# A change to a kernel

A Trainium2 kernel in Tile. Each change is traced through the code before it is run; then its result is given, and at the end why.

## The inputs

From the reference program:

~~~python
D_MODEL = 1024
BATCH = 1
SEQ = 256
DEPTH = 2
N_MIXERS = 4
EPS = 1e-6
Q_BLOCK = 128
CHUNK = 128
MLA_HEADS = 8
MLA_NOPE = 128
MLA_ROPE = 64
MLA_V = 128
MLA_Q_LORA = 384
MLA_KV_LORA = 256
ROPE_THETA = 10000.0
DIFF_HEADS = 8
DIFF_HD = D_MODEL // (2 * DIFF_HEADS)
MLSTM_HEADS = 8
MLSTM_QK = D_MODEL // 2 // MLSTM_HEADS
MLSTM_V = D_MODEL // MLSTM_HEADS
RET_HEADS = D_MODEL // 256
RET_QK = 256
RET_V = 2 * D_MODEL // RET_HEADS
FFN_HIDDEN = 2816
CONV_W = 3
DEPTH_2 = 1
HEAD_DIM = 64
MOBA_HEADS = 8
MOBA_BLOCK = 256
MOBA_TOPK = 3
DSA_HEADS = 8
DSA_MAX_TOPK = 256
IDX_HEADS = 8
IDX_DIM = 64
N_GROUPS = 4
EXPERTS_PER_GROUP = 8
N_EXPERTS = N_GROUPS * EXPERTS_PER_GROUP
EXPERT_TOPK = 2
EXPERT_FF = 512
DISPATCH_BLOCK = 256
Q_CHUNK = 128
RMS_EPS = 1e-6
NEG = -1e30
MOBA_WIDTH = MOBA_HEADS * HEAD_DIM
DSA_WIDTH = DSA_HEADS * HEAD_DIM
IDX_SCALE = (IDX_HEADS * IDX_DIM) ** -0.5
IN_COLS = sum(IN_SIZES)
SPLIT_POINTS = tuple(int(v) for v in np.cumsum(IN_SIZES)[:-1])
def setup_inputs(seed=0):
    out = dict(first_inputs(seed))
    for name, value in second_inputs(seed + 1).items():
        if name != "x":
            out[name + "_2"] = value
    return out
def setup_inputs(seed=0):
    import zlib
    import numpy as np
    out = dict(_drawn_inputs(seed))
    spreads = {}
    factors = {'ffn_conv_b': 3.262,
     'diff_subln_g': 3.859,
     'g_mix_2': 4.96,
     'g_ffn_2': 4.033,
     'b_group_2': 8.0,
     'b_expert_2': 8.0,
     'g_final_2': 2.836}
    for name, (base, spread) in spreads.items():
        noise = np.random.default_rng([zlib.crc32(name.encode()), seed]).standard_normal(out[name].shape)
        drawn = base * np.exp(spread * noise) if base else spread * noise
        out[name] = __import__('jax').numpy.asarray(drawn.astype(out[name].dtype))
    for name, factor in factors.items():
        out[name] = (out[name] * factor).astype(out[name].dtype)
    return out
~~~

## The kernel

This version passes the check below. Parts that the changes do not touch are left out, as marked.

~~~python
import itertools
import math
from contextlib import ExitStack, contextmanager
import numpy as np
import concourse.bass as bass
import concourse.tile as tile
from concourse import mybir
from concourse._compat import with_exitstack
FT = mybir.dt.float32
FR = mybir.dt.float32r
BF = mybir.dt.bfloat16
I32 = mybir.dt.int32
U32 = mybir.dt.uint32
AF = mybir.ActivationFunctionType
OP = mybir.AluOpType
# ... lines 16 to 19 left out
T = 256
# ... lines 21 to 47 left out
class Net:
# ... lines 49 to 65 left out
    def ps(self, shape=(512,)):
        return self.t(self.pp, (512,), FT, "ps", 8)
# ... lines 68 to 73 left out
    def wload(self, src, shape):
# ... lines 75 to 83 left out
        self.nc.sync.dma_start(v, src)
# ... lines 85 to 87 left out
    def wsplit(self, raw, n, *where, eng=None):
# ... lines 89 to 96 left out
        self.nc.scalar.activation(v(hi), raw, AF.Copy)
# ... lines 98 to 104 left out
    def bcast(self, pool, src, n=D, tag="gb"):
        t = self.t(pool, (n,), FT, tag, 1)
        self.nc.sync.dma_start(t, src.partition_broadcast(128))
# ... lines 108 to 123 left out
    def rsqrt(self, ssq, n):
        v = self.nc.vector
        x, q, y, t = [self.small(n) for _ in range(4)]
        self.nc.scalar.activation(q, ssq, AF.Sqrt, scale=1.0 / 128, bias=self.eps)
# ... lines 128 to 136 left out
    def root(self, s):
        self.nc.scalar.activation(s[:, 4:5], s[:, 1:2], AF.Sqrt, bias=s[:, 2:3])
        self.nc.vector.tensor_scalar(s[:, 3:4], s[:, 1:2], s[:, 2:3], -0.5, op0=OP.add, op1=OP.mult)
    def rstd_end(self, s, rooted=False):
        v = self.nc.vector
        x, q, y, t = [s[:, i:i + 1] for i in range(3, 7)]
        if not rooted:
            self.root(s)
        v.reciprocal(y, q)
        v.scalar_tensor_tensor(t, y, y, x, op0=OP.mult, op1=OP.mult)
        v.scalar_tensor_tensor(y, t, 1.5, y, op0=OP.add, op1=OP.mult)
        return y
    def square(self, p, s, i, j=None):
        j = self.t(self.dp, (512,), BF, "junk", 1) if j is None else j
        self.nc.scalar.activation(j, p, AF.Square, scale=1.0 / 32.0, accum_out=s[:, i:i + 1])
    def table(self, f, src=None):
        return self.nc.scalar.activation(self.small(1), self.eps if src is None else src, f)
# ... lines 154 to 162 left out
    def evac(self, ps, hi, lo):
        a = self.nc.scalar.activation(hi, ps, AF.Copy)
        d = self.nc.vector.tensor_sub(lo, ps, hi.bitcast(FT))
        return a.ins, d.ins
    def transposed(self, y, n, hi, lo, b):
        for k0 in range(0, n, 4):
# ... lines 169 to 173 left out
            sl = lambda x: x[:, k0:k0 + m, b * 128:(b + 1) * 128]
            x = self.evac(pv, sl(hi), sl(lo))
# ... lines 176 to 178 left out
    def gain(self, src, eng=None):
        self.gp = self.t(self.dp, (D,), FT, "gain", 1)
        (eng or self.nc.scalar).dma_start(self.gp, src.partition_broadcast(128))
    def halves(self, x):
        return [x[:, :512], x[:, 512:]]
    def gained(self, b, eng):
        w = [self.t(self.np, (512,), FT, f"nu{n}", 2) for n in range(2)]
        for n in range(2):
            if eng[n]:
                sl = slice(n * 512, (n + 1) * 512)
                x = eng[n].tensor_mul(w[n], self.h[:, b, sl], self.gp[:, sl])
                if eng[n] is self.nc.gpsimd:
                    self.pool_ins = x
        return w
# ... lines 193 to 201 left out
    def spun(self, w, r):
        self.nc.vector.tensor_scalar(w[0], w[0], r, None, op0=OP.mult)
        self.nc.scalar.activation(w[1], w[1], AF.Copy, scale=r)
# ... lines 205 to 208 left out
    def hi(self, q, xT, b, i):
        return self.nc.scalar.activation(xT[0][:, 4 * i:4 * i + 4, b * 128:(b + 1) * 128], q[i], AF.Copy)
    def lo(self, q, xT, b, i):
        sl = lambda x: x[:, 4 * i:4 * i + 4, b * 128:(b + 1) * 128]
        return self.nc.vector.tensor_sub(sl(xT[1]), q[i], sl(xT[0]).bitcast(FT))
# ... lines 214 to 216 left out
        self.after = [x.ins for x in (self.pool_ins, a, d)]
    def first(self, gnext):
        nc = self.nc
        xT = self.xt()
        with self.phase("np") as self.np, self.ordered():
            self.table(AF.Sqrt)
            s = [self.small(8) for _ in range(2)]
            w, dg = [], []
            for b in range(2):
                for i, p in enumerate(self.halves(self.h[:, b])):
                    self.square(p, s[b], i)
                self.rstd_begin(s[b])
                dg.append(self.diag(self.rstd_end(s[b])))
                w.append(self.gained(b, ((nc.gpsimd, nc.gpsimd), (nc.vector, nc.vector))[b]))
# ... lines 231 to 235 left out
    def finish(self, accs, g, gnext, work, steady=True):
        nc, v, h = self.nc, self.nc.vector, self.h
        sl = [slice(0, 512), slice(512, 1024)]
# ... lines 239 to 241 left out
        self.table(AF.Sqrt, self.positive)
        work(0)
        work(1)
        with self.ordered():
            sa, sh, u = [[self.small(8) for _ in range(2)] for _ in range(2)] + [[[None, None], [None, None]]]
            def mul(b, n):
                u[b][n] = self.t(self.np, (512,), FT, f"nu{n}", 2)
                v.tensor_mul(u[b][n], accs[b][n], g[:, sl[n]])
            def add(b, r, n):
                v.scalar_tensor_tensor(h[:, b, sl[n]], u[b][n], r, h[:, b, sl[n]], op0=OP.mult, op1=OP.add)
            self.square(accs[0][0], sa[0], 0)
            mul(0, 0)
            self.rstd_begin(sa[0])
            self.square(accs[0][1], sa[0], 1)
            mul(0, 1)
            self.root(sa[0])
            r3 = self.rstd_end(sa[0], True)
            for n in range(2):
                add(0, r3, n)
            for n in range(2):
                self.square(h[:, 0, sl[n]], sh[0], n)
            w0 = self.gained(0, (nc.gpsimd, nc.gpsimd))
            mul(1, 0)
            self.rstd_begin(sh[0])
            self.root(sh[0])
            for n in range(2):
                self.square(accs[1][n], sa[1], n)
            q0 = self.turned(w0, self.diag(self.rstd_end(sh[0], True)))
            self.rstd_begin(sa[1])
            mul(1, 1)
            self.root(sa[1])
            r2 = self.rstd_end(sa[1], True)
            xT = self.xt()
            for i in range(2):
# ... lines 276 to 278 left out
                self.square(h[:, 1, sl[i]], sh[1], i)
            w1 = self.gained(1, (nc.gpsimd, nc.gpsimd))
# ... lines 281 to 286 left out
            self.root(sh[1])
            q1 = spin(w1, self.rstd_end(sh[1], True))
# ... lines 289 to 306 left out
    def out_mm(self, ks, bs=(0, 1), ns=(0, 1)):
        aT, _, pieces, accs, done = self.o
        ks = list(ks)
        if not accs:
            accs.extend(self.acc() for _ in range(2))
        for b in bs:
            for n in ns:
                for k in ks:
                    a = [x[:, k, b * 128:(b + 1) * 128] for x in aT]
                    self.mm3(accs[b][n], a, [x[:, n * 512:(n + 1) * 512] for x in pieces[k]], k == 0, k == 7)
# ... lines 317 to 333 left out
    def to_ffn(self, gpost, gnext, pool=None):
        g = self.bcast(pool, gpost) if pool else None
        def end():
            gb = g or self.bcast(self.np, gpost)
            return lambda accs, work: self.finish(accs, gb, gnext, work)
# ... lines 339 to 377 left out
    def zeroed(self, tag):
# ... lines 379 to 381 left out
        for j in range(2):
            r = slice(64 * (1 - j), 64 * (1 - j) + 64)
# ... lines 384 to 386 left out
    def rope_split(self, ps, out):
        v = self.nc.vector
        u = self.A((T,), "ru")
        def put(w):
            v.tensor_add(u, u, w)
            for j, (hi, lo) in enumerate(out):
                r = slice(64 * j, 64 * j + 64) if len(out) > 1 else slice(0, 128)
                self.nc.scalar.activation(hi[r], u[r], AF.Copy)
                v.tensor_sub(lo[r], u[r], hi[r].bitcast(FT))
        return self.rope_from(ps, u, True, put)
    def rope_from(self, ps, out, later=False, put=None):
# ... lines 398 to 400 left out
        nc.scalar.activation(u, ps, AF.Copy)
        for q in range(4):
            a, b = 32 * q, 32 * (q ^ 1)
            nc.scalar.activation(w[a:a + 32], ps[b:b + 32], AF.Copy)
        nc.gpsimd.tensor_mul(u, u, self.cos)
        nc.gpsimd.tensor_mul(w, w, self.sin)
        if put:
            return lambda: put(w)
# ... lines 409 to 411 left out
    def mla_begin(self):
# ... lines 413 to 416 left out
        for j in range(4):
            for t, name, n in zip(self.lat_w, ("mla_w_dq", "mla_w_dkv"), (384, 320)):
# ... lines 419 to 424 left out
    def mla_split(self, j, *where):
        out = []
        for i, n in ((0, 768), (1, 640)):
            raw = self.lat_w[i][:, j * n:(j + 1) * n]
            hi, lo = where[i] if len(where) > i else self.pair(n)
            self.nc.scalar.activation(hi, raw, AF.Copy)
# ... lines 431 to 433 left out
    def mla(self, xT):
# ... lines 435 to 440 left out
        with self.phase("mla") as self.ap:
# ... lines 442 to 444 left out
            accs = [self.acc() for _ in range(2)]
            def latent(b, js):
                for j in js:
                    for kk in range(2):
                        k = 2 * j + kk
                        a = [x[:, k, b * 128:(b + 1) * 128] for x in xT]
                        for i, n in ((0, 384), (1, 320)):
                            self.mm3(accs[b][i][:, :n], a, [x[:, kk * n:(kk + 1) * n] for x in self.lat[j][i]], k == 0, k == 7)
# ... lines 453 to 470 left out
            def normed(b):
                v = nc.vector
                aq, ak = accs[b]
                s, x, q, y1, t = [self.small(2) for _ in range(5)]
                y = ys[:, b]
                nc.scalar.activation(y[:, 384:640], ak[:, :256], AF.Square, accum_out=s[:, 1:2], scale=math.sqrt(384 / 256))
                nc.scalar.activation(y[:, :384], aq[:, :384], AF.Square, accum_out=s[:, 0:1])
                nc.scalar.activation(q, s, AF.Sqrt, scale=1.0 / 384.0, bias=self.eps)
# ... lines 479 to 485 left out
                for z in range(2):
                    nc.scalar.activation(y[:, 640 + 64 * z:704 + 64 * z], ak[:, 256:320], AF.Copy)
# ... lines 488 to 504 left out
            with self.settled():
                self.table(AF.Exp)
# ... lines 507 to 522 left out
            scale = 192 ** -0.5
            oT = self.xt()
            cur = {}
            def project(hd, _):
                q, pr, jj = hd // 4, hd // 2 % 2, hd % 2
                tv = tq[q][:, :2304].rearrange("p (k h c) -> p k h c", k=3, h=4)
                if jj == 0:
                    with self.settled():
                        wr = self.wsplit(tv[:, :, 2 * pr:2 * pr + 2, 128:], 384, self.ap, "r", 1)
                        cur["nope"] = self.wsplit(tv[:, :, 2 * pr:2 * pr + 2, :128], 768)
# ... lines 533 to 546 left out
            def scores(hd, st):
                qn, qr = st
                sc = self.ps().rearrange("p (b k) -> p b k", b=2)
                for b in range(2):
                    bs = slice(b * 128, (b + 1) * 128)
# ... lines 552 to 555 left out
                nc.vector.tensor_scalar(mx, mx, -scale, None, op0=OP.mult)
                pb = A((2, T), "P", bufs=2)
                sm = self.small(2)
                for b in range(2):
                    nc.scalar.activation(pb[:, b], sc[:, b], AF.Exp, scale=scale, bias=mx[:, b:b + 1], accum_out=sm[:, b:b + 1])
# ... lines 561 to 577 left out
    def att_T(self, pr, split=False):
        pt = self.ps().rearrange("p (k q) -> p k q", k=2)
        for b in range(2):
            for kb in range(2):
                self.nc.tensor.transpose(pt[:, kb, b * 128:(b + 1) * 128], pr[b][:, kb * 128:(kb + 1) * 128], self.ident)
        if split:
            pT = self.pair(2 * T, self.ap, "PT", 2)
            self.evac(pt.rearrange("p k q -> p (k q)"), *pT)
            return [x.rearrange("p (k q) -> p k q", k=2) for x in pT]
        pT = self.A((2, T), "PT", bufs=2)
        self.nc.scalar.activation(pT, pt, AF.Copy)
        return pT
    def bproj(self, out, w, xT, sl=slice(0, T), ks=range(8)):
        for k in ks:
            self.mm3(out[:, sl], [x[:, k * 128:(k + 1) * 128] for x in w], [x[:, k, sl] for x in xT], k == 0, k == 7)
# ... lines 593 to 629 left out
    def diff(self, xT):
        nc, ins, A = self.nc, self.ins, self.A
        wq = ins["diff_w_qkv"][0].rearrange("(k p) n -> p k n", p=128)
        scale = 0.125
        with self.phase("lag") as lag:
            end = self.to_ffn(ins["norm_g"][1, 1], ins["g_mix_2"][0], lag)
            self.diff_heads(xT, wq, scale, lag)
            return self.proj_out(end, 5)
    def diff_heads(self, xT, wq, scale, lag):
        nc, ins, A = self.nc, self.ins, self.A
        with self.phase("diff") as self.ap:
# ... lines 641 to 656 left out
            def project(hd, _):
# ... lines 658 to 664 left out
                nc.scalar.activation(kp, p, AF.Copy)
# ... lines 666 to 668 left out
                nc.scalar.activation(qq, p, AF.Copy)
                bias = A((2, T), "bias", bufs=2)
                with self.settled():
                    nc.gpsimd.tensor_scalar(bias, self.const(C_DIST, 512).rearrange("p (b k) -> p b k", b=2), -(2.0 ** -(hd + 1)) / scale, None, op0=OP.mult)
                return qq, kp, bias
            def weigh(hd, st):
# ... lines 675 to 677 left out
                for b in range(2):
                    for j in range(2):
                        r = slice(64 * j, 64 * j + 64)
                        nc.tensor.matmul(sc2[j][:, b], qq[r, b * 128:(b + 1) * 128], kp[r], start=True, stop=True)
                for b in range(2):
# ... lines 683 to 685 left out
                    for j in range(2):
                        nc.vector.tensor_tensor_reduce(out=s[:, j], in0=sc[j], in1=bias[:, b], scale=1.0, scalar=-3e38, op0=OP.add, op1=OP.max, accum_out=mx[:, j:j + 1])
                    nc.vector.tensor_scalar(mx, mx, -scale, None, op0=OP.mult)
                    for j in range(2):
                        nc.scalar.activation(s[:, j], s[:, j], AF.Exp, scale=scale, bias=mx[:, j:j + 1], accum_out=sm[:, j:j + 1])
# ... lines 691 to 701 left out
            def values(hd, pT):
# ... lines 703 to 710 left out
                nc.scalar.activation(o[:, :, hd - g], po, AF.Copy)
                for b in range(2):
                    j = self.t(self.dp, (512,), BF, "junk", 1)
# ... lines 714 to 721 left out
            def put(p, at):
                hi, lo = [at(x) for x in oT]
                a = nc.scalar.activation(hi, p, AF.Copy, scale=sg)
                d = nc.vector.scalar_tensor_tensor(lo, p, sg, hi.bitcast(FT), op0=OP.mult, op1=OP.subtract)
                return a.ins, d.ins
            def turn(g):
                if g == 0:
                    oT[:] = self.xt()
                o, n = cur[g][0], group[g][1]
                for b in range(2):
                    p = self.ps()
                    for hh in range(n):
                        nc.tensor.transpose(p[:, hh * 128:(hh + 1) * 128], o[:, b, hh], self.ident)
                    self.after = put(p[:, :n * 128].rearrange("p (h t) -> p h t", h=n), lambda x: x[:, g:g + n, b * 128:(b + 1) * 128])
            st, pT = {}, {}
            for t in range(8):
# ... lines 738 to 747 left out
                if t == 6:
                    turn(0)
# ... lines 750 to 757 left out
            with self.ordered():
                pa = weigh(7, st[7])
                self.table(AF.Sqrt, self.positive)
# ... lines 761 to 770 left out
                turn(3)
                normed(6)
                mm(2)
                turn(6)
                self.out_mm((3, 4, 5, 6, 7), (0,))
    def masked_scores(self, q, kp, mask):
        nc, A = self.nc, self.A
        scale = 0.125
        seg = (slice(0, 128), slice(128, 384))
        mx, sm, rc = self.small(4), self.small(4), self.small(4)
        ss = []
        half = lambda x, j: x[64 * j:64 * j + 64]
        scs = [self.ps() for _ in range(2)]
        for b in range(2):
            for j in range(2):
                nc.tensor.matmul(scs[j][:, seg[b]], half(q, j)[:, b * 128:(b + 1) * 128], half(kp, j)[:, :128 * (b + 1)], start=True, stop=True)
        for j in range(2):
            sc = scs[j]
            s = A((384,), "hs", bufs=4)
            for b in range(2):
                nc.vector.tensor_tensor_reduce(out=s[:, seg[b]], in0=sc[:, seg[b]], in1=mask[:, seg[b]], scale=1.0, scalar=-3e38, op0=OP.add, op1=OP.max, accum_out=mx[:, 2 * j + b:2 * j + b + 1])
            ss.append(s)
        nc.vector.tensor_scalar(mx, mx, -scale, None, op0=OP.mult)
        for j in range(2):
            for b in range(2):
                i = 2 * j + b
                nc.scalar.activation(ss[j][:, seg[b]], ss[j][:, seg[b]], AF.Exp, scale=scale, bias=mx[:, i:i + 1], accum_out=sm[:, i:i + 1])
# ... lines 798 to 803 left out
    def masked_T(self, ss):
        out = []
        for s in ss:
            pt = self.ps()
            for i in range(3):
                self.nc.tensor.transpose(pt[:, i * 128:(i + 1) * 128], s[:, i * 128:(i + 1) * 128], self.ident)
            pT = self.A((384,), "hpT", bufs=3)
            self.nc.scalar.activation(pT, pt[:, :384], AF.Copy)
            out.append(pT)
        return out
    def masked_values(self, pTs, v, pr, oT):
        po = self.ps()
        for j in range(2):
            cs = slice((2 * pr + j) * 64, (2 * pr + j + 1) * 64)
            r = slice(64 * j, 64 * j + 64)
            self.nc.tensor.matmul(po[r, 0:256], v[:, 0, cs], pTs[j][:, 0:256], start=True, stop=False)
            self.nc.tensor.matmul(po[r, 128:256], v[:, 1, cs], pTs[j][:, 256:384], start=False, stop=True)
# ... lines 821 to 837 left out
    def hyb_heads(self, xT, oTs):
        nc, A, load = self.nc, self.A, self.hyb_load
        wi = self.ins["w_in_2"][0].rearrange("(k p) n -> p k n", p=128)
        with self.phase("hatt") as self.ap:
# ... lines 842 to 853 left out
            def value_proj(c):
                v = A((2, 512), "hv", bufs=2)
# ... lines 856 to 871 left out
            for a, b, c, d in ((0, 72, 0, 72), (72, 128, 8, 64)):
                nc.scalar.activation(cols(hi)[:, :, a:b], tw[:, :, c:d], AF.Copy)
# ... lines 874 to 877 left out
            nc.scalar.activation(wiT[64:72], p[64:72], AF.Copy, scale=IDX_SCALE)
            ki = A((T,), "ki")
            kraw = A((T,), "iacc", bufs=2)
            for z in range(2):
                nc.scalar.activation(kraw[64 * z:64 * z + 64], p[0:64], AF.Copy)
# ... lines 883 to 886 left out
            def index_weights():
# ... lines 888 to 890 left out
                nc.scalar.activation(wiv.rearrange("p b h -> p (b h)"), p[:, :16], AF.Copy)
            mask = A((384,), "dmask")
            cau = self.const(C_CAU, 384)
            def index(b, sums):
                nk = 128 * (b + 1)
                ms = mask[:, 0:128] if b == 0 else mask[:, 128:384]
                cs = cau[:, 0:128] if b == 0 else cau[:, 128:384]
                ac = A((T,), "iacc", bufs=2)[:, :nk]
                m = 512 // nk
                for h0 in range(0, 8, 2 * m):
                    rows = [slice(64 * j, 64 * j + 64) for j in range(2)]
# ... lines 902 to 906 left out
                    for rl, p in zip(rls, pj):
# ... lines 908 to 915 left out
                nc.vector.tensor_add(ac, ac, cs)
                def select(r):
# ... lines 918 to 924 left out
                    nc.vector.tensor_add(ms, ac, cs)
# ... lines 926 to 954 left out
            def gate(m, z):
                def go():
                    if (m, z) == (0, 0):
                        self.gates_load(0)
                    if z == 0:
                        self.pg.append(self.ps().rearrange("p (z t) -> p z t", z=2))
                    self.bproj(self.pg[m][:, z], self.chunk(self.tg[z], 512, m), xT)
                return go
# ... lines 963 to 965 left out
    def gates_load(self, half):
        nc, w = self.nc, lambda n: self.ins[n + "_2"][0]
        self.tg = [self.hyb_load(3656 + z * 1024 + half * 512, 512) for z in range(2)]
        tpp = self.t(self.wp, (4096,), FT, "w", self.NW)
        self.tp = [tpp[:, z * 2048:(z + 1) * 2048] for z in range(2)]
        for z, n in enumerate(("w_proj_a", "w_proj_b")):
            nc.sync.dma_start(self.tp[z].rearrange("p (k n) -> p k n", k=4), w(n)[:, half * 512:(half + 1) * 512].rearrange("(k p) n -> p k n", p=128))
    def hyb_gates(self, xT, oTs, mixT):
        nc, A = self.nc, self.A
        with self.phase("hout") as self.ap:
            for half in range(2):
                if half:
                    self.gates_load(half)
# ... lines 979 to 985 left out
                for m in range(4):
# ... lines 987 to 998 left out
                    self.evac(sg[:, 0], mixT[0][:, half * 4 + m], mixT[1][:, half * 4 + m])
# ... lines 1000 to 1009 left out
    def to_moe(self):
# ... lines 1011 to 1038 left out
        def go(accs, work):
            self.table(AF.Sqrt, self.positive)
# ... lines 1041 to 1045 left out
            def turned(b, n):
# ... lines 1047 to 1050 left out
                nc.scalar.activation(yT[b, n], p.rearrange("p (k t) -> p k t", k=4), AF.Copy)
# ... lines 1052 to 1055 left out
            def half(b, n):
                sl = slice(n * 512, (n + 1) * 512)
                v.tensor_add(h[:, b, sl], h[:, b, sl], accs[b][n])
                self.square(h[:, b, sl], ss[b], n)
                (nc.gpsimd, v)[n].tensor_mul(ys[b][:, sl], h[:, b, sl], self.gp[:, sl])
            self.accs = accs
            def kept(b, n):
                nc.tensor.matmul(accs[b][n], self.ident, h[:, b, n * 512:(n + 1) * 512], start=True, stop=False)
            def scale(b):
                self.rstd_begin(ss[b])
                self.root(ss[b])
            def scaled(b):
                rs.append(self.rstd_end(ss[b], True))
# ... lines 1069 to 1071 left out
            def high(b, n):
                yk, hi, _ = part(b, n)
                nc.scalar.activation(hi, yk, AF.Copy)
# ... lines 1075 to 1082 left out
            with self.in_order():
                half(0, 0)
                half(0, 1)
# ... lines 1086 to 1088 left out
                half(1, 0)
                low(0, 0, v)
                scale(0)
# ... lines 1092 to 1105 left out
                half(1, 1)
                kept(0, 0)
                scale(1)
# ... lines 1109 to 1125 left out
                for b in range(2):
                    nc.gpsimd.tensor_add(self.gate[:, b], asg[:, b], one[:, b, 1])
                    nc.gpsimd.tensor_sub(self.p1[:, b:b + 1], m8[b][:, 1:2], m8[b][:, 0:1])
                self.rstd = rs
        return go
    def gates(self, tmp):
        nc, v, p1 = self.nc, self.nc.vector, self.p1
        eg, gw, dn, gj = self.small(8).rearrange("p (b g) -> p b g", b=2), self.small(2), self.small(2), self.small(4).rearrange("p (b j) -> p b j", b=2)
        tmp = tmp.rearrange("p (b e) -> p b e", b=2)
        v.tensor_sub(eg, self.lg[:, :, 0:4], self.gm[:, :, None].to_broadcast([128, 2, 4]))
        nc.scalar.activation(eg, eg, AF.Exp)
        nc.scalar.activation(p1, p1, AF.Exp)
        v.reduce_sum(gw, eg, axis=AX.X)
        v.tensor_scalar(dn, p1, 1.0, None, op0=OP.add)
        v.tensor_mul(gw, gw, dn)
        v.reciprocal(gj[:, :, 0], gw)
        v.tensor_mul(gj[:, :, 1], gj[:, :, 0], p1)
        for b in range(2):
            v.tensor_scalar(tmp[:, b], self.gate[:, b], 2.0, gj[:, b, 1:2], op0=OP.is_equal, op1=OP.mult)
            v.tensor_scalar(self.gate[:, b], self.gate[:, b], 1.0, gj[:, b, 0:1], op0=OP.is_equal, op1=OP.mult)
        v.tensor_add(self.gate, self.gate, tmp)
    def spill(self, key):
        v = self.nc.vector
        for r in range(2):
            v.tensor_scalar(key[:, r], self.rp[:, 64:96], 64.5 + 128 * r, None, op0=OP.is_gt)
        kv = key.rearrange("p r e -> p (r e)")
        v.tensor_mul(kv, kv, self.io[:, 0:64])
        it, m8, f8, n1 = self.it, self.small(8), self.small(8), self.small(1)
        v.max(m8, kv)
        v.tensor_scalar(it[:, 1], m8, 32.5, None, op0=OP.is_gt)
        v.scalar_tensor_tensor(it[:, 0], it[:, 1], -32.0, m8, op0=OP.mult, op1=OP.add)
        v.tensor_scalar(it[:, 1], it[:, 1], 128.0, 64.0, op0=OP.mult, op1=OP.add)
        v.tensor_scalar(f8, m8, 0.5, None, op0=OP.is_gt)
        v.reduce_sum(n1, f8, axis=AX.X)
        v.tensor_copy(self.ni, n1)
        v.tensor_scalar(f8, it[:, 0], -1.0, 0.0, op0=OP.add, op1=OP.max)
        v.tensor_copy(self.ei, f8)
    def wtile(self):
        where = SLOTS[self.wi % len(SLOTS)]
        self.wi += 1
        pool, tag, bufs = {"e": (self.mw0, "mw", 2), "w": (self.wp, "w", self.NW)}.get(where) or (self.mwa[int(where)], "mw", 1)
        return self.t(pool, (4096,), FT, tag, bufs)
    def wslot(self, name, p, x):
        t = self.wtile()
        tv = t.rearrange("p (z k n) -> p z k n", z=2, k=4)
# ... lines 1171 to 1179 stand in the diff
            for c0, c1 in (((0, 2), (2, 3), (3, 4)) if x else ((0, 4),)):
                for z in range(2):
                    go(tv[:, z, c0:c1], src[:, z, c0:c1, x * 512:(x + 1) * 512])
        return t
# ... lines 1184 to 1192 stand in the diff
        return r
    def row_scales(self, dg):
        p = self.ps()[:, :T]
        for b in range(2):
            self.nc.vector.tensor_scalar(dg[:, b], self.ident, self.rstd[b], None, op0=OP.mult)
        self.nc.gpsimd.memset(dg[:, 2], 1.0)
        for b in range(2):
# ... lines 1200 to 1210 stand in the diff
    def fetch(self, n):
        for _ in range(n):
            self.ahead.append(self.wslot(*self.order.pop(0)))
    def in_order(self):
        E = mybir.EngineType
        return self.tc.manual_schedule(engines={E.PE, E.Activation, E.DVE, E.Pool})
    def moe(self):
        with self.in_order():
            self.pairs(range(8))
        self.overflow()
        with self.in_order():
            self.pairs(range(8, 16))
            self.final(self.accs)
    def pairs(self, ps):
        nc, v, io, accs = self.nc, self.nc.vector, self.io, self.accs
        mm = nc.tensor.matmul
        A = lambda shape, tag, dt=FT, bufs=1: self.t(self.ep, shape, dt, tag, bufs)
        if ps[0] == 0:
            self.ys = [[self.t(self.ex, (512,), FR, f"ys{x}{n}", 1) for n in range(2)] for x in range(2)]
        ys = self.ys
        spread = lambda x, b, g: x[:, b, 4 * g:4 * g + 4, None].to_broadcast([128, 4, 64])
        def where(g):
            oh = A((2, 4, 64), "oh", FR)
            for b in range(2):
                v.tensor_tensor(oh[:, b], spread(self.rank, b, g), io[:, None, :64].to_broadcast([128, 4, 64]), op=OP.is_equal)
            return oh
        def gated(g, oh):
            og = A((2, 4, 64), "og")
            for b in range(2):
                nc.gpsimd.tensor_mul(og[:, b], oh[:, b].bitcast(FT), spread(self.gate, b, g))
            return og
        def gather(oh, xg, k0):
            p = self.ps().rearrange("p (k s) -> p k s", k=2)
            for k in range(2):
                n = 0
                for b in range(2):
                    for x in self.xs:
                        mm(p[:, k], x[:, b, k0 + k], oh[:, b].rearrange("p e s -> p (e s)"), start=n == 0, stop=n == 3)
                        n += 1
            nc.scalar.activation(xg[:, k0:k0 + 2], p, AF.Copy)
        def up(q, xg, oh):
            wt = self.weights()
            p = self.ps()
            for k in range(8):
                if oh is not None and k % 4 == 0:
                    gather(oh, xg, k)
                    gather(oh, xg, k + 2)
                for z in range(2):
                    c0, o = (2 * q + z) * 64, z * 2048 + k % 4 * 512
                    mm(p[64 * z:64 * z + 64], xg[:, k, c0:c0 + 64], wt[k // 4][:, o:o + 512], start=k == 0, stop=k == 7)
            return p
        def slots(q, og):
            gp = self.ps()[:, :T]
            for b in range(2):
                nc.tensor.transpose(gp[:, b * 128:(b + 1) * 128], og[:, b, 2 * q:2 * q + 2].rearrange("p e s -> p (e s)"), self.ident)
            GT, gs, r = self.t(self.ex, (T,), FR, "GT", 2), self.small(1, "gs", bufs=2), self.t(self.ex, (1,), FT, "rg", 2)
            self.row_scale(gp, r)
            v.tensor_scalar(GT, gp, 0.0, None, op0=OP.is_gt)
            v.reduce_sum(gs, gp, axis=AX.X)
            return GT, gs, r
        def down(hT, wt, n, gs, last):
            p = self.ps()
            for c in range(4):
                for z in range(2):
                    x, o = (n, c * 512) if last else (c // 2, c % 2 * D + n * 512)
                    o += z * 2048
                    mm(p[64 * z:64 * z + 64], hT[:, c, 64 * z:64 * z + 64], wt[x][:, o:o + 512], start=c == 0, stop=c == 3)
            nc.scalar.activation(ys[0][n], p, AF.Copy, scale=gs)
            v.scalar_tensor_tensor(ys[1][n], p, gs, ys[0][n].bitcast(FT), op0=OP.mult, op1=OP.subtract)
        def collect(GT, n, last):
            for x in range(2):
                for b in range(2):
                    mm(accs[b][n], GT[:, b * 128:(b + 1) * 128], ys[x][n], start=False, stop=last and x == 1)
        before, now = None, None
        oh, xg = where(ps[0] // 2), A((8, 256), "xg")
        if ps[0] == 0:
            self.gates(A((4, 128), "hT")[:, 0, :64])
            dg = A((4, 128), "hid")
        og = gated(ps[0] // 2, oh)
        for p in ps:
            g, q = divmod(p, 2)
            more = q == 1 and p != ps[-1]
            if more:
                oh = where(g + 1)
                og = gated(g + 1, oh)
            h1 = up(q, xg, oh if p == ps[0] else None)
            if p == 0:
                self.row_scales(dg)
                self.spill(A((4, 128), "hT")[:, 0, :64].rearrange("p (r e) -> p r e", r=2))
            if now is None:
                now = slots(q, og)
# ... lines 1302 to 1316 stand in the diff
                    gather(oh, xg, k)
            if p != ps[-1]:
                now = slots(1 - q, og)
            wt = self.weights()
            for n in range(2):
                down(hT, wt, n, gs, p == 15)
            before = GT
        for n in range(2):
            collect(before, n, ps[-1] == 15)
    def overflow(self):
        nc, tc = self.nc, self.tc
        n = nc.values_load(self.ni[0:1, 0:1], min_val=0, max_val=7)
        A = lambda shape, tag, dt=FT, bufs=1: self.t(self.ep, shape, dt, tag, bufs)
        own = A((2, 4, 64), "oh", FR), A((2, 4, 64), "og"), A((8, 256), "xg"), A((4, 128), "hid"), A((4, 128), "hT")
        wt, ps = [self.wtile() for _ in range(3)], [self.ps() for _ in range(4)]
        with tc.If(n > 0):
            with tc.For_i(0, n, 1):
                self.overflowing(wt, ps, *own)
    def overflowing(self, wt, ps, oh, og, xg, hid, hT):
        nc, v, io, it, ei, accs = self.nc, self.nc.vector, self.io, self.it, self.ei, self.accs
        mm = nc.tensor.matmul
        xf = xg.rearrange("p k s -> p (k s)")
        xg, GT, ys = xf[:, :1024].rearrange("p (k s) -> p k s", k=8), xf[:, 1024:1280], xf[:, 1280:1792]
        tmp, t2 = hT[:, 0, :32], [self.small(8) for _ in range(2)]
        rs, gs, i2, r = self.small(2), self.small(2), self.small(8, "i2", I32, 1), self.small(1)
        e = nc.sync.value_load(ei[0:1, 0:1], min_val=0, max_val=31)
        for t, name in zip(wt, ("w1_2", "w3_2", "w2_2")):
            src = self.ins[name][0][bass.ds(e, 1)].rearrange("o a b -> (o a) b")
            nc.sync.dma_start(t, src.rearrange("(p k) n -> p (k n)", p=128))
        for b in range(2):
            v.scalar_tensor_tensor(tmp, io[:, :32], it[:, 0, 0:1], self.rank[:, b], op0=OP.is_equal, op1=OP.mult, accum_out=rs[:, b:b + 1])
            v.scalar_tensor_tensor(tmp, io[:, :32], it[:, 0, 0:1], self.gate[:, b], op0=OP.is_equal, op1=OP.mult, accum_out=gs[:, b:b + 1])
        v.tensor_scalar(rs, rs, it[:, 1, 0:1], None, op0=OP.subtract)
        ohv = oh.rearrange("p b e s -> p b (e s)")[:, :, :128]
        ogv = og.rearrange("p b e s -> p b (e s)")[:, :, :128]
        for b in range(2):
            v.tensor_scalar(ohv[:, b], io, rs[:, b:b + 1], None, op0=OP.is_equal)
            v.tensor_scalar(ogv[:, b], ohv[:, b].bitcast(FT), gs[:, b:b + 1], None, op0=OP.mult)
        for k in range(8):
            p = ps[k % 2][:, :128]
            i = 0
            for b in range(2):
                for x in self.xs:
                    mm(p, x[:, b, k], ohv[:, b], start=i == 0, stop=i == 3)
                    i += 1
            v.tensor_copy(xg[:, k], p)
        gp = ps[2]
        for b in range(2):
            nc.tensor.transpose(gp[:, b * 128:(b + 1) * 128], ogv[:, b], self.ident)
        v.tensor_copy(GT, gp[:, :T])
        self.row_scale(GT, r)
        for z in range(2):
            for k in range(8):
                mm(ps[z], xg[:, k], wt[z][:, k * 512:(k + 1) * 512], start=k == 0, stop=k == 7)
        self.silu(ps[0], hid, r)
        self.product(ps[1], hid, r)
        self.turn(hid, hT, ps[3])
        for q in range(2):
            p = ps[q]
            for c in range(4):
                mm(p, hT[:, c], wt[2][:, c * D + q * 512:c * D + (q + 1) * 512], start=c == 0, stop=c == 3)
            v.tensor_copy(ys, p)
            for b in range(2):
                mm(accs[b][q], GT[:, b * 128:(b + 1) * 128], ys, start=False, stop=False)
        for r in range(2):
            v.tensor_copy(t2[r][:, 0:7], it[:, r, 1:8])
            v.tensor_copy(it[:, r, 0:7], t2[r][:, 0:7])
        v.tensor_copy(i2[:, 0:7], ei[:, 1:8])
        v.tensor_copy(ei[:, 0:7], i2[:, 0:7])
    def final_gain(self):
        nc = self.nc
        w = self.wtile()
        self.gp, one, self.y = w[:, 0:D], w[:, D:D + 128], w[:, 2 * D:].rearrange("p (b n d) -> p b n d", b=2, n=2)
        self.junk = self.t(self.ep, (2, 4, 64), FR, "oh", 1).rearrange("p b e s -> p (b e s)")[:, :256].bitcast(BF)
        g = self.y.rearrange("p b n d -> p (b n d)")[:, :D]
        nc.gpsimd.memset(one, 1.0)
        nc.gpsimd.tensor_mul(g.rearrange("p (q k) -> p q k", k=8), self.ident[:, :, None].to_broadcast([128, 128, 8]), self.gf[:, None, :].to_broadcast([128, 128, 8]))
        for n in range(2):
            p = self.ps()
            nc.tensor.matmul(p, one, g[:, n * 512:(n + 1) * 512], start=True, stop=True)
            nc.scalar.activation(self.gp[:, n * 512:(n + 1) * 512], p, AF.Copy)
    def final(self, accs):
# ... lines 1399 to 1423 stand in the diff
            first, self.ep = open_("moe0"), open_("moe")
            self.mwa = [first] + [open_(f"moe{i}") for i in range(1, 4)]
            self.ex = open_("ex")
            self.moe()
    def up_load(self, i, m0):
        wu = self.ins["ffn_w_up"][i].rearrange("(k p) n -> p k n", p=128)
        n = min(4, 22 - m0) * 128
        return [self.wload(wu[:, :, o + m0 * 128:o + m0 * 128 + n], (8, n)) for o in (0, FH)]
    def ffn_head(self, i):
        t = self.up_load(i, 0)
        return t, self.aproj_head(t[0])[1]
    def ffn(self, i, xT, gnext):
        nc, ins, A = self.nc, self.ins, self.A
        wd = ins["ffn_w_down"][i].rearrange("(m p) n -> p m n", p=128)
        accs = [self.acc() for _ in range(2)]
        with self.phase("ffn") as self.ap, self.phase("ffnn") as self.np:
            with self.settled():
                self.table(AF.Gelu_apprx_tanh)
            g = self.bcast(self.np, ins["norm_g"][i, 3])
            cr, cw = A((4, 128), "cv", bufs=3), A((4, 44), "cw")
            nc.scalar.dma_start(cr[:44, :3], ins["ffn_conv_w"][i].rearrange("j (m p) -> m j p", p=128))
            nc.scalar.dma_start(cr[:44, 3], ins["ffn_conv_b"][i].rearrange("(m p) -> m p", p=128))
            def down(m, b, hT, pd, ns=(0, 1)):
                for n in ns:
                    self.mm3(accs[b][n], [x[:, b * 128:(b + 1) * 128] for x in hT], [x[:, n * 512:(n + 1) * 512] for x in pd], m == 0, m == 21)
            def taps():
                p = self.ps()
                for j in range(4):
                    nc.tensor.transpose(p[:, j * 44:(j + 1) * 44], cr[:44, j], self.ident[:44, :44])
                nc.vector.tensor_copy(cw, p[:, :176].rearrange("p (j m) -> p j m", j=4))
            last = []
            def flush():
                m, hT, t = last.pop(0)
                with self.settled():
                    pd = self.wsplit(t, D, self.ap, "d", self.LAG)
                for b in range(2):
                    down(m, b, hT, pd)
            for m0 in range(0, 22, 4):
                ng = min(4, 22 - m0)
                (tg, _), (tv, _) = self.up_load(i, m0)
                td, _ = self.wload(wd[:, m0:m0 + ng, :], (ng, D))
                if m0 == 0:
                    fx = A((2, 512), "fx")
                    self.aproj(tg, xT, lambda b: fx[:, b])
                for mm in range(ng):
                    m = m0 + mm
                    up = self.ps().rearrange("p (a t) -> p a t", a=2)
                    for a, tt in ((1, tv), (0, tg)):
                        if a == m0 == 0:
                            for b in range(2):
                                nc.tensor.transpose(up[:, 0, b * 128:(b + 1) * 128], fx[:, b, m * 128:(m + 1) * 128], self.ident)
                        else:
                            self.bproj(up[:, a], self.chunk(tt, ng * 128, mm), xT)
# ... lines 1477 to 1479 left out
                    for a in range(2):
                        mi = m + 22 * a
                        nc.scalar.activation(cv[:, a], up[:, a], AF.Identity, scale=cw[:, 1, mi:mi + 1], bias=cw[:, 3, mi:mi + 1])
                        nc.vector.scalar_tensor_tensor(cv[:, a, 1:], up[:, a, :T - 1], cw[:, 0, mi:mi + 1], cv[:, a, 1:], op0=OP.mult, op1=OP.add)
                        nc.vector.scalar_tensor_tensor(cv[:, a, :T - 1], up[:, a, 1:], cw[:, 2, mi:mi + 1], cv[:, a, :T - 1], op0=OP.mult, op1=OP.add)
# ... lines 1485 to 1490 left out
                    hT = [A((T,), f"hT{x}", FR, self.SKEW + 2) for x in range(2)]
                    self.evac(ge, hT[0], hT[1])
                    last.append((m, hT, td[:, mm * D:(mm + 1) * D]))
# ... lines 1494 to 1497 left out
            last = [(m, hT, self.wsplit(t, D, self.ap, "d", self.LAG)) for m, hT, t in last]
            def work(b):
                for n in range(2):
                    for m, hT, pd in last:
                        down(m, b, hT, pd, (n,))
            return self.finish(accs, g, gnext, work, True)
# ... lines 1504 to 1506 left out
def kernel_body(ctx, tc, ins, out, stop=None):
    net = Net(ctx, tc, ins, out)
    net.NW, net.NS, net.wi, net.LAG, net.SKEW = 5, 3, 0, 5, 4
    net.ahead, net.order = [], [(name, p, x) for p in range(16) for name in ("w1_2", "w3_2", "w2_2") for x in range(2)]
# ... lines 1511 to 1528 left out
_INS = ["x", "norm_g", "ffn_w_up", "ffn_conv_w", "ffn_conv_b", "ffn_w_down", "mla_w_dq", "mla_q_norm_g", "mla_w_uq",
        "mla_w_dkv", "mla_kv_norm_g", "mla_w_ukv", "mla_w_o", "diff_w_qkv", "diff_lambda", "diff_subln_g", "diff_w_o",
        "g_mix_2", "w_in_2", "w_proj_a_2", "w_proj_b_2", "w_out_2", "g_ffn_2", "w_group_2", "b_group_2", "w_expert_2",
        "b_expert_2", "w1_2", "w3_2", "w2_2", "g_final_2"]
_OUTS = [((1, 256, 1024), "float32")]
def kernel(**inputs):
# ... lines 1535 to 1541 left out
    for name, a in given.items():
        arrays[f"in_{name}_dram"] = a
        ins[name] = nc.dram_tensor(f"in_{name}_dram", a.shape, mybir.dt.from_np(a.dtype), kind="ExternalInput").ap()
# ... lines 1545 to 1550 left out
~~~

## The check

Each version is built for the chip and then run in the instruction-level simulator with its race detector on. The run must end, and the outputs must be finite and agree with the reference within bounds. A version can fail by a data race, a semaphore race, a deadlock, NaN or inf, wrong values, a read of memory that it has not written, or a refusal by the build. The simulator fills memory that was never written with NaN and refuses most reads of bytes that still belong to an earlier tile. Tile gives a tile its slot at its first write; tiles of one tag take their slots in the order in which the code first writes them, while other ready work may be reordered; a deadlock over slots is found when the kernel is built.

## Change 1, to the kernel above

~~~diff
--- before.py
+++ after.py
@@ -1171,9 +1171,9 @@
         src = self.ins[name][0][2 * p:2 * p + 2].rearrange("z (p k) n -> p z k n", p=128)
         go = self.nc.sync.dma_start
         if name != "w2_2":
-            m = 2 if p == 15 else 4
-            for k in range(0, 4, m):
-                go(tv[:, :, k:k + m], src[:, :, 4 * x + k:4 * x + k + m])
+            cuts = (0, 4) if p < 15 else (0, 2, 3, 4) if x and name == "w3_2" else (0, 2, 4)
+            for a, b in zip(cuts, cuts[1:]):
+                go(tv[:, :, a:b], src[:, :, 4 * x + a:4 * x + b])
         elif p < 15:
             go(t.rearrange("p (z k n) -> p z k n", z=2, k=2), src[:, :, 2 * x:2 * x + 2])
         else:
@@ -1184,9 +1184,9 @@
     def silu(self, h1, hid, r):
         hv = hid.rearrange("q c p -> q p c")
         self.nc.scalar.activation(hv, h1.rearrange("q (p c) -> q p c", c=4), AF.Silu, scale=r)
-    def product(self, h3, hid, r):
-        hv = hid.rearrange("q c p -> q p c")
-        self.nc.vector.scalar_tensor_tensor(hv, h3.rearrange("q (p c) -> q p c", c=4), r, hv, op0=OP.mult, op1=OP.mult)
+    def product(self, h3, hid, r, cs=slice(0, 4)):
+        hv = hid.rearrange("q c p -> q p c")[:, :, cs]
+        self.nc.vector.scalar_tensor_tensor(hv, h3.rearrange("q (p c) -> q p c", c=4)[:, :, cs], r, hv, op0=OP.mult, op1=OP.mult)
     def row_scale(self, gT, r):
         j = self.t(self.ex, (T,), BF, "rj", 1)
         self.nc.vector.scalar_tensor_tensor(j, gT, 0.0, self.rb, op0=OP.is_gt, op1=OP.mult, accum_out=r)
@@ -1200,11 +1200,11 @@
             self.nc.tensor.matmul(p[:, b * 128:(b + 1) * 128], dg[:, 2], dg[:, b], start=True, stop=True)
         self.rb = self.t(self.ex, (T,), FT, "rb", 1)
         self.nc.scalar.activation(self.rb, p, AF.Copy)
-    def turn(self, hid, hT, pt):
-        for c in range(4):
+    def turn(self, hid, hT, pt, cs=(0, 4)):
+        a, b = cs
+        for c in range(a, b):
             self.nc.tensor.transpose(pt[:, c * 128:(c + 1) * 128], hid[:, c], self.ident)
-        self.nc.scalar.activation(hT.rearrange("p c s -> p (c s)"), pt, AF.Copy)
-        return hT
+        self.nc.scalar.activation(hT[:, a:b].rearrange("p c s -> p (c s)"), pt[:, a * 128:b * 128], AF.Copy)
     def weights(self):
         self.fetch(2 - len(self.ahead))
         return [self.ahead.pop(0) for _ in range(2)]
@@ -1302,15 +1302,26 @@
             GT, gs, r = now
             hid, hT = A((4, 128), "hid"), A((4, 128), "hT")
             self.silu(h1, hid, r)
-            h3 = up(q, xg, None)
-            self.product(h3, hid, r)
-            if before:
-                collect(before, 0, False)
             if p == 15:
-                self.final_gain()
-            self.turn(hid, hT, self.ps())
-            if before:
-                collect(before, 1, False)
+                self.table(AF.Sqrt)
+                for n in range(2):
+                    collect(before, n, False)
+                h3 = up(q, xg, None)
+                halves = slice(0, 2), slice(2, 4)
+                for c in halves:
+                    self.product(h3, hid, r, c)
+                for c in halves:
+                    self.turn(hid, hT, self.ps(), (c.start, c.stop))
+            else:
+                h3 = up(q, xg, None)
+                self.product(h3, hid, r)
+                if before:
+                    collect(before, 0, False)
+                self.turn(hid, hT, self.ps())
+                if before:
+                    collect(before, 1, False)
+                if p == 14:
+                    self.final_gain()
             if more:
                 xg = A((8, 256), "xg")
                 for k in range(0, 8, 2):
@@ -1399,25 +1410,32 @@
         nc, v, y = self.nc, self.nc.vector, self.y
         o = self.out[0].rearrange("(b p) d -> p b d", p=128)
         s = [self.small(8) for _ in range(2)]
-        def half(b, n):
-            self.square(accs[b][n], s[b], n, self.junk)
-            if n == 0:
-                v.tensor_mul(y[:, b, n], accs[b][n], self.gp[:, :512])
-        def put(b, r):
-            nc.scalar.activation(y[:, b, 0], y[:, b, 0], AF.Copy, scale=r)
-            v.scalar_tensor_tensor(y[:, b, 1], accs[b][1], r, self.gp[:, 512:], op0=OP.mult, op1=OP.mult)
-            for n in range(2):
-                nc.sync.dma_start(o[:, b, n * 512:(n + 1) * 512], y[:, b, n])
+        sl = [slice(0, 512), slice(512, 1024)]
+        def gained(b, n):
+            v.tensor_mul(y[:, b, n], accs[b][n], self.gp[:, sl[n]])
+        def put(b, n, r):
+            if n:
+                nc.scalar.activation(y[:, b, n], y[:, b, n], AF.Copy, scale=r)
+                nc.scalar.dma_start(o[:, b, sl[n]], y[:, b, n])
+            else:
+                v.tensor_scalar(y[:, b, n], y[:, b, n], r, None, op0=OP.mult)
+                nc.sync.dma_start(o[:, b, sl[n]], y[:, b, n])
         for b in range(2):
-            half(b, 0)
+            self.square(accs[b][0], s[b], 0, self.junk)
+            gained(b, 0)
             self.rstd_begin(s[b])
-        self.table(AF.Sqrt, s[1][:, 0:1])
-        half(0, 1)
-        r = self.rstd_end(s[0])
-        half(1, 1)
-        self.root(s[1])
-        put(0, r)
-        put(1, self.rstd_end(s[1], True))
+        for b in range(2):
+            self.square(accs[b][1], s[b], 1, self.junk)
+            if b == 0:
+                gained(0, 1)
+            self.root(s[b])
+        r = self.rstd_end(s[0], True)
+        gained(1, 1)
+        for n in (0, 1):
+            put(0, n, r)
+        r = self.rstd_end(s[1], True)
+        for n in (0, 1):
+            put(1, n, r)
     def moe_all(self):
         with ExitStack() as more:
             open_ = lambda name: more.enter_context(self.phase(name))
~~~

### Trace

1. The diff, hunk by hunk.
- `wslot`: cut points of the w1/w3 loads. p<15 has `(0, 4)`, p=15 has `(0, 2, 4)`, and w3 with x=1 has `(0, 2, 3, 4)`. Touches weight tiles and DRAM slices.
- `product`: optional column slice `cs` on `hid` and `h3`.
- `turn`: optional range `cs`, no return value. Touches `hid`, `hT`, one PSUM tile.
- `pairs`: p=15 gets its own branch with the Sqrt table, both collects before `up`, and product and turn in halves. `final_gain` moves from p=15 to the end of the p=14 block. Touches tags "ps", "oh", weight slots, `ys`, `accs`.
- `final`: new order of squares and gains, all four quarters kept in `y`, scaling split between engines, and stores on the sync and scalar queues.

2. Weight cuts. The conditional parses as `(0,4) if p<15 else ((0,2,3,4) if x and w3 else (0,2,4))`. For w3, x=1, the zipped pairs are (0,2), (2,3), (3,4). Destination `tv[:, :, a:b]` has k=4; source `4 * x + a:4 * x + b` gives 4:6, 6:7, 7:8 of k=8. Every element lands exactly once. For p<15 one load covers 0:4, as m=4 did. Closed.

3. `product`. With cs=0:2, `hid` seen as q p c has shape [128,128,2]. `h3` as q (p c) with c=4, sliced the same way, is also [128,128,2]. The second half covers c=2,3. `silu` wrote all of `hid` beforehand. Only one tensor input is in PSUM; `r` is a per-partition pointer. The default slice gives the old operand, which `overflowing` uses. Closed.

4. `turn`. The first call transposes c=0,1 into columns 0:256 of its tile and reads `pt[:, 0:256]` into `hT[:, 0:2]`. The second is on a fresh tile: columns 256:512 are written by c=2,3 and exactly `pt[:, 256:512]` is read into `hT[:, 2:4]`. Is an unwritten half of either PSUM tile read? The slice `a * 128:b * 128` closes that. The printed callers, in `pairs` and `overflowing`, ignore the return value. `down` reads `hT` c=0..3 after both copies, so all of it is written.

5. PSUM slots. Tag "ps" has 8 buffers, four of them held by `accs`. At p=15, h1 is read by `silu` first. Then h3 is written and read by both products, followed by two turn tiles and two down tiles. Does an in-order PE write need a slot whose reader stands later? At the second turn tile the live ones are at most h3, the first turn tile and the second: three of four, and h3's readers stand earlier on DVE. At p=14, `final_gain` takes two tiles, each read by an ACT copy right after its matmul; h3 and the turn tile have had their readers issued. No cycle.

6. Early collect at p=15. `before` is p=14's GT, and `ys` holds p=14's down output, written at the end of trip 14. The new order collects n=0 and n=1, then `up`. The p=15 `down` overwrites `ys` after both collects. "GT" has 2 buffers: GT14 and GT15 are live, and no third is taken since `slots` runs only for `p != ps[-1]`. The stop flag remains only in the last `collect(before, n, ps[-1] == 15)`, and no collect uses start=True, so the accumulations are the same sums.

7. `final_gain` at p=14. Is "oh" (1 buffer) still needed when `junk` takes it? The last `where` runs at p=13 for g=7. Its readers are `gated` and the gathers of p=13. Trip 14 has q=0, so `more` is false and its `up` gathers nothing since p is not ps[0]. Its `slots` reads `og`, not `oh`. `junk` is first written in `final`, after all of them. Closed.

8. Weight slot held by `final_gain`. It is now followed by w2 of p=14 (2 tiles) and p=15 (6 tiles): 8 later `wtile` calls against 2 before. Could one of them need the pinned slot, whose last reader is in `final`? That would be a deadlock. The printed pools give "mw" 2, "w" NW=5 and `mwa` 4 single buffers: 11 in all. If the cycle names each once, the pinned place returns only on the 11th later call, and 8 fall short of it. Within tag "w", at most four later tiles use the four other buffers. The `SLOTS` list is left out, so its evenness is not visible. For the tile's own slot, under that cycle, the earlier tenant is 11 calls back, about p=12's w2, long since read. `ahead` is emptied by each `weights()` unless prefetched, which does not alter the count materially.

9. Contents of that tile. `self.gp` is at 0:1024, `one` at 1024:1152, `y` at 2048:4096, with `g` on the first 1024 of `y`. Pool writes `one` and `g`, PE reads both, ACT writes `gp`. Nothing printed between p=14 and `final` uses `self.gp`, `self.y` or `self.junk`. `final` overwrites `g` through `gained(0, 0)` and `gained(0, 1)` after the PE reads, a WAR dependency on one tile.

10. `self.table(AF.Sqrt)` at p=15 reads `self.eps` and writes a scratch `small(1)` which nobody reads. It stands after the last Silu. Later ACT work is Copy, Square and Sqrt; Copy is filler in every set by the Trainium skill's ScalarE page, and the build places any needed load. It replaces the table call removed from `final`, so the scratch count is equal.

11. `final` statistics. Per b: square 0 to s0, `rstd_begin`, then square 1 to s1, then `root`. The body of `rstd_begin` is left out, but `finish` calls it between square 0 and square 1 as well, and `root` adds column 1 with column 2 as bias. `root` writes columns 4 and 3, and `rstd_end(s, True)` reads 3 and 4 and writes 6 and 5. All are written first. `r` is column 5 of a separate s[b], so the second `r` does not overwrite the first.

12. `final` output. `gained` runs for (0,0), (1,0), (0,1), (1,1), each before its `put`. n=0 is scaled in place on DVE, n=1 in place on ACT. The in-place operands coincide exactly, so a 2-port DVE mode reads and writes the same positions. ACT squares and DVE gains read the same `accs` bank; the Trainium skill's PSUM page makes simultaneous reads a collision, but dependencies at bank level order them, and the program orders square before gain each time without a cycle.

13. Stores. `o[:, b, sl[n]]` covers four disjoint quarters. The scalar-queue DMA reads SBUF just written by ACT; issue order alone would not suffice, but the dependency on `y[:, b, n]` gives it a completion wait. That wait needs only the earlier ACT copy, so the in-order ACT queue moves on. No cast or PSUM operand is involved.

14. Weighing. No certain fault appears. The riskiest new access is the longer-held `final_gain` weight tile; 8 later calls against 11 buffers close it if the unseen list is even. Next is the "oh" reuse, closed by the `more` condition. A pass is forecast, with the residual risk a slot deadlock.

Verdict before the run: it passes the check (chance of passing: 86 in 100).

### Result

The version passed the check.

## Why change 1 passed

A near version was refused by the build:

~~~text
AssertionError: Valid range for Sqrt on the Scalar Engine is [0.0, 3.32306998946229e35], got -0.1309404
~~~

From that version to this one:

~~~diff
--- before.py
+++ after.py
@@ -1304,5 +1304,5 @@
             self.silu(h1, hid, r)
             if p == 15:
-                self.table(AF.Sqrt, hid[:, 0, 0:1])
+                self.table(AF.Sqrt)
                 for n in range(2):
                     collect(before, n, False)
~~~

The easiest place to break is the table preload at p=15. `table` runs a real activation on its source, so the source must be legal for Sqrt even though the result goes to a scratch `small(1)`. The passing line is `self.table(AF.Sqrt)`, and `self.eps if src is None else src` then picks `self.eps`. The fill of `self.eps` is left out, but `rsqrt` also adds it as a Sqrt bias, and the run accepted it as an input.

The near version differs only in `hid[:, 0, 0:1]`. `self.silu(h1, hid, r)` had just written those bytes, and Silu goes slightly below zero for negative inputs. The message fits this: "Valid range for Sqrt on the Scalar Engine is [0.0, 3.32306998946229e35], got -0.1309404". The message does not name the instruction; the single differing line makes this call the source.

The rule comes from the message. The preload that the change deletes from `final` read `s[1][:, 0:1]`, an accumulated square and therefore non-negative.

The other changed parts hold by their own lines: the halves of `turn` read only the columns they wrote, and `more` is false at p=14 (q is 0) and at p=15 (p is `ps[-1]`), so no `where` writes "oh" again before `junk` takes it.

On a chip. No chip run of this version is shown, and a pass in the simulator leaves that open.

The trace in hindsight. The forecast was right. Step 10 handled the deciding line: it noted that the preload "reads `self.eps`" and that nobody reads the result, but did not test whether the source lies in Sqrt's input range, which is what the near version violated. Recounted for step 8: 2 tiles of w2 at p=14 plus 6 at p=15 give 8 later calls, against 2 + 5 + 4 = 11 buffers. That step rests on the left-out `SLOTS` list, and step 11 on the left-out body of `rstd_begin`. The pass settles both doubts for this build: no slot deadlock, and right statistics.

To carry over. When an activation is issued only to preload a table, check that its source can hold only values in the function's accepted range, even if the result is discarded; a Silu output can be negative and is no source for Sqrt.
